# A change to a kernel

A Trainium2 kernel in raw Bass. Each change is traced through the code before it is run; then its result is given, and at the end why.

## The inputs

From the reference program:

~~~python
D_MODEL = 1024
BATCH = 1
SEQ = 1024
DEPTH = 1
CHUNK = 64
Q_BLOCK = 128
MEM_LEN = 256
POOL_WIDTH = D_MODEL
POOL_WINDOWS = (2, 4, 8, 16)
POOL_GROUPS = len(POOL_WINDOWS)
POOL_GROUP_DIM = POOL_WIDTH // POOL_GROUPS
DIFF_HEADS = 8
DIFF_HEAD_DIM = 64
DIFF_WIDTH = DIFF_HEADS * 2 * DIFF_HEAD_DIM
LAMBDA_INIT_BASE = 0.8
LAMBDA_INIT_AMP = 0.6
LAMBDA_INIT_RATE = 0.3
REL_BUCKETS = 32
REL_MAX_DIST = 128
CROSS_HEADS = 4
CROSS_HEAD_DIM = D_MODEL // CROSS_HEADS
D_FF = 4 * D_MODEL
IN_WIDTH = POOL_WIDTH + 3 * DIFF_WIDTH
EPS = 1e-6
NEG_INF = -1e30
kernel_name = "hybrid_pool_diffattn_gated_encoder"
_drawn_inputs = setup_inputs
def setup_inputs(seed: int = 0) -> dict:
    key = jax.random.key(seed)
    ks = jax.random.split(key, 32)
    f32 = jnp.float32
    def nrm(k, shape, fan_in):
        return jax.random.normal(k, shape, f32) * (fan_in ** -0.5)
    def gain(k, shape):
        return 1.0 + 0.05 * jax.random.normal(k, shape, f32)
    L = DEPTH
    return {
        "x": jax.random.normal(ks[0], (BATCH, SEQ, D_MODEL), f32),
        "mem": jax.random.normal(ks[1], (BATCH, MEM_LEN, D_MODEL), f32),
        "norm_mix_g": gain(ks[2], (L, D_MODEL)),
        "w_in": nrm(ks[3], (L, D_MODEL, IN_WIDTH), D_MODEL),
        "w_pool_group": nrm(ks[4], (L, POOL_GROUPS, POOL_GROUP_DIM, POOL_GROUP_DIM), POOL_GROUP_DIM),
        "pool_scale": gain(ks[5], (L, POOL_WIDTH)),
        "w_a_proj": nrm(ks[6], (L, POOL_WIDTH, D_MODEL), POOL_WIDTH),
        "lambda_q1": 0.1 * jax.random.normal(ks[7], (L, DIFF_HEAD_DIM), f32),
        "lambda_k1": 0.1 * jax.random.normal(ks[8], (L, DIFF_HEAD_DIM), f32),
        "lambda_q2": 0.1 * jax.random.normal(ks[9], (L, DIFF_HEAD_DIM), f32),
        "lambda_k2": 0.1 * jax.random.normal(ks[10], (L, DIFF_HEAD_DIM), f32),
        "subln_g": gain(ks[11], (L, 2 * DIFF_HEAD_DIM)),
        "rel_bias": 0.1 * jax.random.normal(ks[12], (REL_BUCKETS, DIFF_HEADS), f32),
        "w_b_proj": nrm(ks[13], (L, DIFF_WIDTH, D_MODEL), DIFF_WIDTH),
        "w_gate": nrm(ks[14], (L, D_MODEL, 2 * D_MODEL), D_MODEL),
        "b_gate": 0.01 * jax.random.normal(ks[15], (L, 2 * D_MODEL), f32),
        "w_out": nrm(ks[16], (L, D_MODEL, D_MODEL), D_MODEL),
        "norm_cross_g": gain(ks[17], (L, D_MODEL)),
        "norm_mem_g": gain(ks[18], (L, D_MODEL)),
        "w_cq": nrm(ks[19], (L, D_MODEL, D_MODEL), D_MODEL),
        "w_ckv": nrm(ks[20], (L, D_MODEL, 2 * D_MODEL), D_MODEL),
        "w_co": nrm(ks[21], (L, D_MODEL, D_MODEL), D_MODEL),
        "norm_mlp_g": gain(ks[22], (L, D_MODEL)),
        "w_ff1": nrm(ks[23], (L, D_MODEL, D_FF), D_MODEL),
        "w_ff2": nrm(ks[24], (L, D_FF, D_MODEL), D_FF),
        "final_norm_g": gain(ks[25], (D_MODEL,)),
    }
def setup_inputs(seed=0):
    import zlib
    import numpy as np
    out = dict(_drawn_inputs(seed))
    spreads = {}
    factors = {'lambda_k1': 200.0,
     'lambda_q2': 8.0,
     'lambda_k2': 8.0,
     'subln_g': 2.698,
     'b_gate': 8.0,
     'norm_cross_g': 8.0,
     'norm_mem_g': 8.0,
     'lambda_q1': 64.0,
     'norm_mlp_g': 6.488}
    for name, (base, spread) in spreads.items():
        noise = np.random.default_rng([zlib.crc32(name.encode()), seed]).standard_normal(out[name].shape)
        drawn = base * np.exp(spread * noise) if base else spread * noise
        out[name] = __import__('jax').numpy.asarray(drawn.astype(out[name].dtype))
    for name, factor in factors.items():
        out[name] = (out[name] * factor).astype(out[name].dtype)
    return out
~~~

## The kernel

This version passes the check below. Parts that the changes do not touch are left out, as marked.

~~~python
from contextlib import ExitStack
import concourse.bass as bass
from concourse import mybir
F32 = mybir.dt.float32
F32R = mybir.dt.float32r
ALU = mybir.AluOpType
ACT = mybir.ActivationFunctionType
AX = mybir.AxisListType
P = 128
S = 1024
D = 1024
KT = D // P
ST = S // P
HALF = 512
HEADS = 8
DH = 64
MEM = 256
CHEADS = 4
CDH = D // CHEADS
CSTEPS = CHEADS * ST // 2
CHUNKS = 4
GROUPS = 4
# ... lines 23 to 26 left out
BL = BW + P
ZP = 16
J_QKV = 0
J_MIXB = J_QKV + 3 * HEADS
J_U = J_MIXB + 2 * KT
J_GRP = J_U + KT
J_MIXA = J_GRP + 2
J_OUT = J_MIXA + 2 * KT
J_CQ = J_OUT + KT
J_CKV = J_CQ + KT
J_CO = J_CKV + 2 * KT
# ... lines 38 to 40 left out
H_U = 2 * J_U
H_GRP = 2 * J_GRP
H_MIXA = H_GRP + 16
H_OUT = H_MIXA + 4 * KT
H_CQ = H_OUT + 2 * KT
H_CKV = H_CQ + 2 * KT
# ... lines 47 to 50 left out
def build(nc, x, mem, norm_mix_g, w_in, w_pool_group, pool_scale, w_a_proj,
# ... lines 52 to 55 left out
    with ctx:
        origin = (nc.sbuf_base + 63) // 64 * 64
        sizes = {}
        def at(name, shape, dt, offset):
            n = 4
            for s in shape[1:]:
                n *= s
            sizes[name] = (offset, offset + n)
            return nc.alloc_sbuf_tensor_at(name, shape, dt, offset=origin + offset)
        K = 1024
        RX, RY, RR, RW, RL = 0, 64 * K, 128 * K, 160 * K, 184 * K
        XH = at("x_hi", [P, KT, S], F32R, RX)
        XL = at("x_lo", [P, KT, S], F32R, RX + 32 * K)
        YH = at("y_hi", [P, KT, S], F32R, RY)
        YL = at("y_lo", [P, KT, S], F32R, RY + 32 * K)
        XN = at("x_natural", [P, ST, D], F32, RR)
        O32 = at("attn_out", [P, HEADS, S], F32, RR)
        M32 = at("gated_sum", [P, KT, S], F32, RR)
        HT = at("residual", [P, KT, S], F32, RR)
        WR = at("w_raw", [P, 2, KT, P], F32, RW)
        WH = at("w_hi", [P, 2, KT, P], F32R, RW + 8 * K)
        WL = at("w_lo", [P, 2, KT, P], F32R, RW + 16 * K)
# ... lines 78 to 84 left out
        IDN = small("ident", [P, P])
        ONES = small("ones", [P, 8])
        CC = small("vectors", [P, 8 * KT + 1])
        GV = CC[:, 0:5 * KT].rearrange("p (i k) -> p i k", k=KT)
        PSC = CC[:, 5 * KT:6 * KT]
        BG = CC[:, 6 * KT:8 * KT]
        GSUB = small("subln", [P, 1])
        SS = small("sum_squares", [P, 8])
        VAR = small("variance", [P, 8])
        SQR = small("root", [P, 8])
        R8 = small("rstd", [P, 8])
        LAM = small("lambda_parts", [P, 8])
# ... lines 97 to 100 left out
        LFREE = o
        QA = at("q_stack", [P, 2, S], F32R, RY)
        KH = at("k_hi_twice", [P, 2, S], F32R, RY + 8 * K)
        KL = at("k_lo_twice", [P, 2, S], F32R, RY + 16 * K)
        ATH = at("probs_t_hi", [P, ST, 2 * P], F32R, RY + 24 * K)
# ... lines 106 to 109 left out
        VL = at("v_lo", [P, ST, P], F32R, LFREE + 8 * K)
        Q32 = at("q_full", [P, S], F32, LFREE)
        K32 = at("k_full", [P, S], F32, LFREE + 4 * K)
        VT = at("v_t", [P, S], F32, LFREE)
# ... lines 114 to 121 left out
        GF = at("first_gates", [P, 2, S], F32, LFREE)
        GT = at("gate_in", [P, 2, HALF], F32, LFREE)
        GS = at("gate", [P, 2, HALF], F32, LFREE + 4 * K)
        AT32 = at("gated_a", [P, 2, HALF], F32, LFREE + 8 * K)
        U32 = at("u_padded", [P, ZP + S], F32, LFREE)
# ... lines 127 to 133 stand in the diff
        CQ32 = at("cq_full", [P, 2, HALF], F32, LFREE)
        MN = at("mem_natural", [P, 2, D], F32, LFREE + 8 * K)
        MSQ = at("mem_squared", [P, D], F32, LFREE + 4 * K)
        MTH = at("mem_t_hi", [P, KT, MEM], F32R, RY)
        MTL = at("mem_t_lo", [P, KT, MEM], F32R, RY + 8 * K)
        CKH = at("ck_hi", [P, KT, MEM], F32R, RY + 16 * K)
        CKL = at("ck_lo", [P, KT, MEM], F32R, RY + 24 * K)
        CVH = at("cv_hi", [P, 2, D], F32R, RY + 32 * K)
        CVL = at("cv_lo", [P, 2, D], F32R, RY + 40 * K)
        CVT = at("cv_t", [P, KT, MEM], F32, RY + 50 * K)
        CP = at("cross_probs", [P, 2, 2 * MEM], F32, RY + 58 * K)
        PTH = at("cross_probs_t_hi", [P, 2, S], F32R, LFREE)
# ... lines 146 to 148 left out
        HG = at("h_gained", [P, KT, S], F32, RY)
# ... lines 150 to 152 left out
        row_scratch = nc.dram_tensor("row_scratch", (HEADS, BL), F32, kind="Internal").ap()
        bias_scratch = nc.dram_tensor("bias_scratch", (HEADS, P * (BL + 1)), F32, kind="Internal").ap()
        def bank(name, n=1):
            return ctx.enter_context(nc.psum_tensor(name, [P, n * 512], F32))
        G = [bank("half0"), bank("half1")]
        SC = bank("score_banks", 2)
# ... lines 159 to 164 stand in the diff
        w_loaded = [sem("w_loaded_even"), sem("w_loaded_odd")]
        w_hi_split = sem("w_hi_split")
        w_split = sem("w_split")
        half_done = sem("half_done")
        half_read = sem("half_read")
# ... lines 170 to 184 left out
        rstd_ready = sem("rstd_ready")
# ... lines 186 to 220 left out
        summed = sem("summed")
        pad_set = sem("pad_set")
        pool_step = sem("pool_step")
        pooled = sem("pooled")
# ... lines 225 to 231 stand in the diff
        acc_zeroed = sem("acc_zeroed")
        h_hi = sem("h_hi")
        h_sq = sem("h_sq")
        h_lo = sem("h_lo")
# ... lines 236 to 238 left out
        mem_loaded = sem("mem_loaded")
        mem_sq = sem("mem_sq")
        mem_scaled = sem("mem_scaled")
# ... lines 242 to 244 left out
        ck_hi = sem("ck_hi")
        cvt_ready = sem("cvt_ready")
        cv_hi = sem("cv_hi")
        cv_lo = sem("cv_lo")
# ... lines 249 to 261 left out
        e_sq = sem("e_sq")
        e_acc = sem("e_acc")
        e_gained = sem("e_gained")
        et_ready = sem("et_ready")
# ... lines 266 to 271 stand in the diff
            return w[:, c0:c0 + P].rearrange("(k p) n -> p k n", p=P)
        w_in_, w_gate_, w_out_, w_a_, w_b_ = w_in[0], w_gate[0], w_out[0], w_a_proj[0], w_b_proj[0]
        w_cq_, w_ckv_, w_co_, w1_, w2_ = w_cq[0], w_ckv[0], w_co[0], w_ff1[0], w_ff2[0]
        def pairs(p):
            return (ST - 1 - p) // 2 + 1
# ... lines 277 to 282 stand in the diff
            for t in range(4):
                sp.dma_start(XN[:, t, :], x_rows[t]).then_inc(x_loaded[t], 16)
            sp.dma_start(IDN[:], identity).then_inc(ident_loaded, 16)
            row = 0
# ... lines 287 to 291 left out
            sp.dma_start(WR[:, 0], cols(w_in_, D)).then_inc(w_loaded[0], 16)
            for t in range(4, ST):
                sp.dma_start(XN[:, t, :], x_rows[t]).then_inc(x_loaded[t], 16)
            sp.dma_start(WR[:, 1], cols(w_in_, 2 * D)).then_inc(w_loaded[1], 16)
# ... lines 296 to 301 left out
            def load_w(src, slot, t=None):
                if t is not None:
                    sp.wait_ge(w_split, t - 1)
# ... lines 305 to 309 left out
            src = row_scratch[0:1, 0:1]
# ... lines 311 to 315 left out
            def bias_view(h, p0, n, width):
                src = bias_scratch[h, P - 1 + BL * p0:P - 1 + BL * p0 + 1]
# ... lines 318 to 321 left out
            def head_loads(h, c, par):
                t = J_QKV + 3 * h
                src = row_scratch[bass.ds(h, 1), 0:1]
# ... lines 325 to 332 left out
                sp.dma_start(BT[64:128, 0:S], bias_at(h, 64, 64, S)).then_inc(bias_loaded, 16)
            def bias_at(h, p0, n, width):
                src = bias_scratch[bass.ds(h, 1), P - 1 + BL * p0:P - 1 + BL * p0 + 1]
# ... lines 336 to 340 left out
            def loop_loads(t0, n, views):
                with sp.Fori(0, n) as i:
                    for s_, v in enumerate(views(i)):
                        load_w(v, s_, t0 + 2 * i + s_)
            def c_at(w, c):
                return w[:, bass.ds(c, P)].rearrange("(k p) n -> p k n", p=P)
            for j in range(2):
                load_w(cols(w_gate_, D + j * P), j, J_MIXB + j)
            for j in range(2):
                load_w(cols(w_b_, j * P), j, J_MIXB + 2 + j)
# ... lines 351 to 362 stand in the diff
            x_cols = x[0].rearrange("(t p) d -> p t d", p=P)
            for j in range(2):
                load_w(cols(w_out_, j * P), j, J_OUT + j)
            for j in range(2):
                sp.wait_ge(summed, 2 * KT)
                sp.dma_start(XC[:, j], x_cols[:, :, j * P:(j + 1) * P]).then_inc(xcol_loaded[j], 16)
            with sp.Fori(1, KT // 2) as i:
                for j in range(2):
                    load_w(c_at(w_out_, i * 2 * P + j * P), j, J_OUT + 2 * i + j)
                    sp.wait_ge(half_done, H_OUT + 4 * i + 2 * j - 2)
                    sp.dma_start(XC[:, j], x_cols[:, :, bass.ds(i * 2 * P + j * P, P)]).then_inc(xcol_loaded[j], 16)
            loop_loads(J_CQ, KT // 2, lambda i: (c_at(w_cq_, i * 2 * P), c_at(w_cq_, i * 2 * P + P)))
            sp.wait_ge(rows_read, 2 * N_CROSS)
            for j in range(2):
                sp.dma_start(MN[:, j, :], mem[0, j * P:(j + 1) * P, :]).then_inc(mem_loaded, 16)
# ... lines 378 to 395 left out
        def _(pool):
            nc.gpsimd.memset(BT[:], 8 * NEG).then_inc(mask_set, 1)
            def split(slot, t, loaded, freed):
                pool.wait_ge(w_loaded[slot], loaded)
                if freed is not None:
                    pool.wait_ge(half_done, freed)
                own_wait(nc.gpsimd.tensor_scalar(WH[:, slot], WR[:, slot], 1.0, 1.0, ALU.mult,
                                                 ALU.mult), mask_set, 1).then_inc(w_hi_split, 1)
                pool.wait_ge(w_hi_split, t + 1)
                nc.gpsimd.tensor_tensor(WL[:, slot], WR[:, slot], WH[:, slot].bitcast(F32),
                                        ALU.subtract).then_inc(w_split, 1)
            def k_hi_copy(h):
                pool.wait_ge(w_split, 3 * h + 3)
                for m in range(2):
# ... lines 410 to 412 left out
                    own_wait(nc.gpsimd.tensor_scalar(KH[rr, m, :], KH[r, m, :].bitcast(F32), 1.0, 1.0, ALU.mult,
                                                     ALU.mult), mask_set, 1).then_inc(k_hi_copied, 1)
# ... lines 415 to 425 left out
            for t in range(3 * (HEADS - 1), 3 * HEADS):
                split(t % 2, t, 16 * (t // 2) + 16, 2 * t - 2)
            k_hi_copy(HEADS - 1)
            with pool.Fori(J_MIXB // 2, J_GRP // 2) as i:
                for j in range(2):
# ... lines 431 to 437 stand in the diff
                with pool.Fori(1, (t1 - t0) // 2) as i:
                    for j in range(2):
# ... lines 440 to 446 stand in the diff
            mm = nc.tensor.matmul
            def job_half(slot, hf, ah, al, ks=range(KT), ready=None, fresh=True):
                r = slice(hf * HALF, (hf + 1) * HALF)
                acc = G[hf][:, :]
                for k in ks:
                    if ready is not None:
                        ready(k)
                    mm(acc, WH[:, slot, k, :], ah[:, k, r], start=fresh and k == 0, stop=False)
                    mm(acc, WH[:, slot, k, :], al[:, k, r], start=False, stop=False)
                    ins = mm(acc, WL[:, slot, k, :], ah[:, k, r], start=False, stop=(k == KT - 1))
                if ks[-1] == KT - 1:
                    ins.then_inc(half_done, 1)
            def start_half(t, H):
                if t is not None:
                    pe.wait_ge(w_split, t + 1)
                if H is not None:
                    pe.wait_ge(half_read, H - 1)
            def job(slot, t, H, ah, al, ready=None):
                for hf in range(2):
                    start_half(t if hf == 0 else None, H + hf)
                    job_half(slot, hf, ah, al, ready=(lambda k, hf=hf: ready(hf, k)) if ready else None)
# ... lines 468 to 478 left out
            def x_transposes(hf, k):
# ... lines 480 to 482 left out
                for t in range(4):
# ... lines 484 to 486 left out
                    ins = nc.tensor.transpose(TB[n % 4][:, t * P:(t + 1) * P],
# ... lines 488 to 491 left out
            def rows(hf, bank=NB):
                for t in range(4):
                    ins = mm(bank[:, t * P:(t + 1) * P], R8[:, 4 * hf + t:4 * hf + t + 1].to_broadcast([P, P]),
                             IDN[:], start=True, stop=True)
                ins.then_inc(rows_ready, 1)
            def stats(sq, t0=0, n=ST):
                for t in range(n):
                    ins = mm(NB[:, t0 + t:t0 + t + 1], sq[:, t * P:(t + 1) * P], ONES[:, 0:1], start=True,
# ... lines 500 to 518 left out
            def v_transposes(h):
                pe.wait_ge(half_read, 6 * h + 6)
                pe.wait_ge(probs_t_read, 8 * h)
                for t in range(ST):
                    ins = nc.tensor.transpose(TP[:, t * P:(t + 1) * P], VT[:, t * P:(t + 1) * P], IDN[:])
                ins.then_inc(vt_ready, 1)
            def scores(h, p, m):
# ... lines 526 to 532 left out
                for c in range(0, kl, HALF):
                    w = min(HALF, kl - c)
                    mm(SC[:, c:c + w], QA[:, m, q * P:(q + 1) * P], KH[:, m, c:c + w], start=True, stop=False)
                    ins = mm(SC[:, c:c + w], QA[:, m, q * P:(q + 1) * P], KL[:, m, c:c + w],
                             start=False, stop=True)
                ins.then_inc(scores_ready, 1)
            def probs_t(h, p):
# ... lines 540 to 543 left out
                for t in range(2 * pairs(p)):
                    ins = nc.tensor.transpose(TP[:, t * P:(t + 1) * P], PM0[:, p % 3, t * P:(t + 1) * P], IDN[:])
                ins.then_inc(probs_t_ready, 1)
            def attend(h, g):
# ... lines 548 to 550 left out
                for t in range(nb):
                    mm(OP[:, 0:2 * P], VH[:, t, :], ATH[:, t, :], start=(t == 0), stop=False)
                    mm(OP[:, 0:2 * P], VH[:, t, :], ATL[:, t, :], start=False, stop=False)
                    ins = mm(OP[:, 0:2 * P], VL[:, t, :], ATH[:, t, :], start=False, stop=(t == nb - 1))
                ins.then_inc(out_ready, 1)
            def piece(par, h, i):
# ... lines 557 to 561 left out
                job_half(slot, hf, XH, XL, ks=[2 * kk, 2 * kk + 1])
            def head_norm(h, hf):
                if hf == 0:
                    pe.wait_ge(rstd_ready, h + 2)
                else:
# ... lines 567 to 573 stand in the diff
                    for _ in range(n):
                        if made < (24 if more else 16):
                            piece(par, h, made)
                            made += 1
                for p in range(ST):
# ... lines 579 to 616 left out
            job(0, J_MIXB + 2, H_MIXB + 4, YH, YL, ready=y_tile_ready)
            job(1, J_MIXB + 3, H_MIXB + 6, YH, YL)
            with pe.Fori(2, KT) as i:
                job(0, i * 2 + J_MIXB, i * 4 + H_MIXB, XH, XL)
                job(1, i * 2 + (J_MIXB + 1), i * 4 + (H_MIXB + 2), YH, YL)
            jobs(J_U, H_U, KT // 2, XH, XL)
            n = H_GRP
# ... lines 624 to 646 stand in the diff
            def out_job(slot, t, H, loaded, ready=None):
                for hf in range(2):
                    start_half(t if hf == 0 else None, H + hf)
                    if hf == 0:
                        pe.wait_ge(xcol_loaded[slot], loaded)
                    for t4 in range(4):
                        mm(G[hf][:, t4 * P:(t4 + 1) * P], XC[:, slot, 4 * hf + t4, :], IDN[:],
# ... lines 654 to 660 stand in the diff
                    out_job(j, i * 2 + (J_OUT + j), i * 4 + (H_OUT + 2 * j), i * 16 + 16)
            def normed_first_job(t, H, norm, rows0, ready, acc_count):
                start_half(t, H)
                job_half(0, 0, YH, YL, ready=lambda k: ready(0, k))
                pe.wait_ge(h_acc, acc_count)
# ... lines 666 to 668 left out
                pe.wait_ge(rstd_ready, norm)
# ... lines 670 to 672 left out
                rows(1)
            normed_first_job(J_CQ, H_CQ, N_CROSS, 2 * N_CROSS - 2, lambda hf, k: pe.wait_ge(h_lo, 2 * k + hf + 1),
                             2 * KT)
            job(1, J_CQ + 1, H_CQ + 2, YH, YL)
            with pe.Fori(1, KT // 2) as i:
# ... lines 678 to 684 stand in the diff
                for t in range(2):
                    ins = nc.tensor.transpose(TB[k % 4][:, t * P:(t + 1) * P], MN[:, t, k * P:(k + 1) * P], IDN[:])
                ins.then_inc(mt_ready, 1)
            def mem_job(slot, t, H, ready=None):
                start_half(t, H)
                for k in range(KT):
                    if ready:
                        ready(k)
                    acc = G[slot][:, 0:MEM]
                    mm(acc, WH[:, slot, k, :], MTH[:, k, :], start=(k == 0), stop=False)
                    mm(acc, WH[:, slot, k, :], MTL[:, k, :], start=False, stop=False)
                    ins = mm(acc, WL[:, slot, k, :], MTH[:, k, :], start=False, stop=(k == KT - 1))
# ... lines 697 to 715 stand in the diff
                    pe.wait_ge(cs_exp, 2 * s - 2)
                for qq in range(2):
                    q = 2 * j + qq
                    acc = SC[:, (s % 2) * HALF + qq * MEM:(s % 2) * HALF + (qq + 1) * MEM]
                    a = slice(q * P, (q + 1) * P)
                    for d in range(2):
                        kk = 2 * c + d
                        mm(acc, XH[:, kk, a], CKH[:, kk, :], start=(d == 0), stop=False)
                        mm(acc, XH[:, kk, a], CKL[:, kk, :], start=False, stop=False)
                        ins = mm(acc, XL[:, kk, a], CKH[:, kk, :], start=False, stop=(d == 1))
# ... lines 726 to 731 stand in the diff
                    for qq in range(2):
                        b = (s % 2) * HALF + t * MEM + qq * P
                        ins = nc.tensor.transpose(TP[:, b:b + P],
                                                  CP[:, s % 2, qq * MEM + t * P:qq * MEM + (t + 1) * P], IDN[:])
                ins.then_inc(cpt_ready, 1)
            def cross_out(v):
                c, hf, dt = v // 4, v // 2 % 2, v % 2
                pe.wait_ge(cpt_lo, 4 * c + 2 * hf + 2)
                pe.wait_ge(half_read, H_CA + v - 1)
                r = slice(hf * HALF, (hf + 1) * HALF)
                cc = slice((2 * c + dt) * P, (2 * c + dt + 1) * P)
                for t in range(2):
                    mm(G[v % 2][:, :], CVH[:, t, cc], PTH[:, t, r], start=(t == 0), stop=False)
                    mm(G[v % 2][:, :], CVH[:, t, cc], PTL[:, t, r], start=False, stop=False)
                    ins = mm(G[v % 2][:, :], CVL[:, t, cc], PTH[:, t, r], start=False, stop=(t == 1))
# ... lines 747 to 753 stand in the diff
                if 0 < s <= CSTEPS:
                    cross_probs_t(s - 1)
                if s >= 3:
                    cross_out(s - 3)
            jobs(J_CO, H_CO, KT // 2, XH, XL,
                 first=lambda hf, k: pe.wait_ge(half_read, H_CA + 4 * (k // 2) + 2 * hf + k % 2 + 1))
            normed_first_job(J_MLP, H_MLP, N_CROSS + 2, 2 * N_CROSS,
# ... lines 761 to 765 left out
            def down(c):
                t0 = J_MLP + KT
                h0 = H_MLP + 2 * KT
                job(0, c * 16 + t0, c * 32 + h0, XH, XL,
                    ready=lambda hf, k: pe.wait_ge(f_lo, c * 16 + (2 * k + hf + 1)))
# ... lines 771 to 785 left out
            for t in range(ST):
# ... lines 787 to 790 left out
                for k in range(KT):
                    ins = nc.tensor.transpose(b[:, k * P:(k + 1) * P], HG[:, k, t * P:(t + 1) * P], IDN[:])
                ins.then_inc(et_ready, 1)
        @block.scalar
        def _(act):
            A = nc.scalar.activation
            def root(norm):
                act.wait_ge(var_ready, norm)
                A(SQR[:], VAR[:], ACT.Sqrt).then_inc(root_ready, 1)
            for hf in range(2):
# ... lines 801 to 809 left out
                for k in range(KT):
                    act.wait_ge(xt_ready, 8 * hf + k + 1)
                    A(XH[:, k, hf * HALF:(hf + 1) * HALF], TB[k % 4], ACT.Copy,
                      scale=GV[:, 0, k:k + 1]).then_inc(xt_hi, 1)
# ... lines 814 to 878 left out
            for i in range(2):
                for hf in range(2):
                    act.wait_ge(half_read, H_MIXB + 2 * i + hf + 1)
                    g = GF[:, 1 - i, hf * HALF:(hf + 1) * HALF]
                    A(g, g, ACT.Sigmoid, bias=BG[:, KT + i:KT + i + 1]).then_inc(gate_done, 1)
            for hf in range(2):
                for k in range(KT):
# ... lines 886 to 888 left out
                    A(YH[:, k, hf * HALF:(hf + 1) * HALF], O32[:, k, hf * HALF:(hf + 1) * HALF],
                      ACT.Copy).then_inc(y_hi, 1)
            def gates(n, H, bias0):
                for hf in range(2):
                    act.wait_ge(half_read, H + hf + 1)
                    own_wait(A(GS[:, hf, :], GT[:, hf, :], ACT.Sigmoid, bias=BG[:, bass.ds(n + bias0, 1)]),
# ... lines 895 to 934 stand in the diff
                    nc.scalar.copy(CVH[:, t, r * HALF:(r + 1) * HALF],
                                   TP[:, t * HALF:(t + 1) * HALF]).then_inc(cv_hi, 1)
            def cross_probs_hi(s):
                c, j = divmod(s, 4)
                act.wait_ge(cpt_ready, s + 1)
                if c:
                    act.wait_ge(half_done, H_CA + 4 * (c - 1) + 2 * (j // 2) + 2)
                b = (s % 2) * HALF
                nc.scalar.copy(PTH[:, :, j * 2 * P:(j + 1) * 2 * P],
                               TP[:, b:b + HALF].rearrange("p (t c) -> p t c", t=2)).then_inc(cpt_hi, 1)
            for s in range(CSTEPS + 3):
                if 0 < s <= CSTEPS:
                    cross_probs_hi(s - 1)
                if s < CSTEPS:
# ... lines 949 to 951 left out
                    for qq in range(2):
                        b = (s % 2) * HALF + qq * MEM
                        A(CP[:, s % 2, qq * MEM:(qq + 1) * MEM], SC[:, b:b + MEM], ACT.Exp,
                          scale=CDH ** -0.5, bias=NM[:, s % 2, qq:qq + 1],
                          accum_out=LS[:, s % 2, qq:qq + 1]).then_inc(cs_exp, 1)
# ... lines 957 to 991 left out
        def _(dve):
            V = nc.vector
            steps = [0]
            def rstd(norm, src, count=None):
                V.tensor_scalar(VAR[:], src, 1.0 / count, EPS, ALU.mult, ALU.add).then_inc(var_ready, 1)
                dve.wait_ge(root_ready, norm)
                V.reciprocal(R8[:], SQR[:]).then_inc(rstd_ready, 1)
# ... lines 999 to 1037 left out
            def take(dst, hf, H):
                dve.wait_ge(half_done, H + hf + 1)
                V.tensor_tensor(dst, G[hf][:, :], RB[:, hf * HALF:(hf + 1) * HALF], ALU.mult).then_inc(half_read, 1)
# ... lines 1041 to 1182 left out
            def los(dst_h, dst_l, src, hi_sem, hi0, lo_sem):
                for hf in range(2):
                    for k in range(KT):
                        r = slice(hf * HALF, (hf + 1) * HALF)
                        dve.wait_ge(hi_sem, hi0 + 8 * hf + k + 1)
                        V.tensor_tensor(dst_l[:, k, r], src[:, k, r], dst_h[:, k, r].bitcast(F32),
                                        ALU.subtract).then_inc(lo_sem, 1)
            los(YH, YL, O32, y_hi, 0, y_lo)
            dve.wait_ge(y_lo, 2 * KT)
            for i in range(2):
                for hf in range(2):
                    n = 2 * i + hf
                    dve.wait_ge(gate_done, n + 1)
                    dve.wait_ge(half_done, H_MIXB + 4 + n + 1)
                    V.tensor_tensor(M32[:, i, hf * HALF:(hf + 1) * HALF], G[hf][:, :],
                                    GF[:, 1 - i, hf * HALF:(hf + 1) * HALF], ALU.mult).then_inc(half_read, 1)
            dve.wait_ge(half_read, H_MIXB + 8)
            with dve.Fori(2, KT) as i:
# ... lines 1201 to 1203 left out
                for hf in range(2):
                    dve.wait_ge(gate_done, i * 2 + hf + 1)
                    dve.wait_ge(half_done, i * 4 + (H_MIXB + 3 + hf))
                    V.tensor_tensor(M32[:, bass.ds(i, 1), hf * HALF:(hf + 1) * HALF], G[hf][:, :], GS[:, hf, :],
                                    ALU.mult).then_inc(half_read, 1)
            dve.wait_ge(half_read, H_U)
            for b in (U32, WA, WB):
# ... lines 1211 to 1221 stand in the diff
                    w = 1 << e
                    if stepn:
                        dve.wait_ge(pool_step, stepn)
                    V.tensor_tensor(dst[:, ZP:ZP + S], src[:, ZP:ZP + S], src[:, ZP - w:ZP + S - w],
                                    ALU.add).then_inc(pool_step, 1)
                    stepn += 1
                    src = dst
                w = 2 << g
                dve.wait_ge(pool_step, stepn)
# ... lines 1231 to 1263 stand in the diff
                    dve.wait_ge(half_done, i * 4 + (H_MIXA + 3 + hf))
                    dve.wait_ge(summed, i * 2 + hf)
# ... lines 1266 to 1273 stand in the diff
            def h_parts(i, n, hf, gain):
                r = slice(hf * HALF, (hf + 1) * HALF)
                dve.wait_ge(h_hi, i + 1)
                V.scalar_tensor_tensor(out=YL[:, n, r], in0=HT[:, n, r], scalar=GV[:, gain, n:n + 1],
                                       in1=YH[:, n, r].bitcast(F32), op0=ALU.mult,
                                       op1=ALU.subtract).then_inc(h_lo, 1)
# ... lines 1280 to 1282 left out
            for n in range(KT):
                for hf in range(2):
                    dve.wait_ge(half_done, H_OUT + 2 * n + hf + 1)
                    V.tensor_copy(HT[:, n, hf * HALF:(hf + 1) * HALF], G[hf][:, :]).then_inc(half_read, 1)
                    dve.wait_ge(half_read, H_OUT + 2 * n + hf + 1)
                    h_parts(2 * n + hf, n, hf, 1)
            dve.wait_ge(stats_ready, 2 * HEADS + 1)
            rstd(N_CROSS, NB[:, 0:8], D)
# ... lines 1291 to 1296 stand in the diff
                    take(CQ32[:, hf, :], hf, H_CQ + 2 * n)
                    dve.wait_ge(cq_hi, 2 * n + hf + 1)
# ... lines 1299 to 1321 stand in the diff
                    c = slice(r_ * HALF, (r_ + 1) * HALF)
                    V.tensor_tensor(CVL[:, t, c], TP[:, t * HALF:(t + 1) * HALF], CVH[:, t, c].bitcast(F32),
                                    ALU.subtract).then_inc(cv_lo, 1)
            def cross_max(s):
# ... lines 1326 to 1330 left out
                V.tensor_scalar(NM[:, s % 2, :], CMX[:, s % 2, :], -(CDH ** -0.5), None,
                                ALU.mult).then_inc(cs_neg, 1)
            def cross_norm(s):
# ... lines 1334 to 1336 left out
                for qq in range(2):
                    p = CP[:, s % 2, qq * MEM:(qq + 1) * MEM]
                    V.tensor_scalar(p, p, RL2[:, s % 2, qq:qq + 1], None, ALU.mult).then_inc(cp_ready, 1)
# ... lines 1340 to 1430 left out
N_CROSS = 2 + HEADS
def residual_static(act, A, nc, n, H, gain, c0, HT, YH, GV, SQ, half_read, h_hi, h_acc, h_sq):
    for hf in range(2):
# ... lines 1434 to 1463 left out
~~~

## The check

Each version is built for the chip and then run in the instruction-level simulator with its race detector on. The run must end, and the outputs must be finite and agree with the reference within bounds. A version can fail by a data race, a semaphore race, a deadlock, NaN or inf, wrong values, a read of memory that it has not written, or a refusal by the build. The simulator fills memory that was never written with NaN and refuses most reads of bytes that still belong to an earlier tile.

## Change 1, to the kernel above

~~~diff
--- before.py
+++ after.py
@@ -127,7 +127,6 @@
         WA = at("window_a", [P, ZP + S], F32, LFREE + 4 * K + 64)
         WB = at("window_b", [P, ZP + S], F32, LFREE + 8 * K + 128)
         PL = at("pooled", [P, S], F32, LFREE + 12 * K + 192)
-        YG = at("pool_mapped", [P, 2, S], F32, LFREE)
         XC = at("x_columns", [P, 2, ST, P], F32, LFREE)
         SQ = at("h_squared", [P, 2, HALF], F32, LFREE + 8 * K)
         ACC = at("sum_of_squares", [P, S], F32, LFREE + 12 * K)
@@ -159,6 +158,7 @@
         TP = bank("transpose_banks", 2)
         OP = bank("out_bank")
         NB = bank("stats_bank")
+        GB = [G[0][:, :], G[1][:, :], SC[:, 0:HALF], SC[:, HALF:S]]
         TB = [TP[:, 0:HALF], TP[:, HALF:S], SC[:, 0:HALF], SC[:, HALF:S]]
         def sem(name):
             return ctx.enter_context(nc.semaphore(name))
@@ -225,7 +225,6 @@
         pool_hi = sem("pool_hi")
         pool_lo = sem("pool_lo")
         yg_hi = sem("yg_hi")
-        yg_lo = sem("yg_lo")
         m_hi = sem("m_hi")
         m_lo = sem("m_lo")
         xcol_loaded = [sem("xcol_loaded_even"), sem("xcol_loaded_odd")]
@@ -266,6 +265,7 @@
         et_read = sem("et_read")
         et_read2 = sem("et_read2")
         out_stored = [sem("out_stored_even"), sem("out_stored_odd")]
+        GROUP_LOADS = 48
         N_VEC = 8
         N_CONST = 5
         def cols(w, c0):
@@ -277,6 +277,7 @@
         def block_scores(p, m):
             return PM0[:, p % 3, :] if m == 0 else PM1[:, p % 2, :]
         block = ctx.enter_context(nc.Block())
+        M_ORDER = [(hf, k) for hf in range(2) for k in range(KT - 1)] + [(0, KT - 1), (1, KT - 1)]
         @block.sync
         def _(sp):
             x_rows = x[0].rearrange("(t p) d -> t p d", p=P)
@@ -351,12 +352,12 @@
             with sp.Fori(2, KT) as i:
                 load_w(c_at(w_gate_, (i + KT) * P), 0, J_MIXB + 2 * i)
                 load_w(c_at(w_b_, i * P), 1, J_MIXB + 2 * i + 1)
-            loop_loads(J_U, KT // 2, lambda i: (c_at(w_in_, i * 2 * P), c_at(w_in_, i * 2 * P + P)))
+            loop_loads(J_U, KT // 2, lambda i: (c_at(w_in_, i * (-2 * P) + (D - P)), c_at(w_in_, i * (-2 * P) + (D - 2 * P))))
             for j in range(2):
                 sp.wait_ge(w_split, J_GRP + j - 1)
                 for gl in range(2):
                     for kt in range(2):
-                        src = w_pool_group[0, 2 * j + gl, kt * P:(kt + 1) * P, :]
+                        src = w_pool_group[0, GROUPS - 1 - 2 * j - gl, kt * P:(kt + 1) * P, :]
                         dst = WR[:, j, 4 * gl + 2 * kt:4 * gl + 2 * kt + 2, :].rearrange("p b n -> p (b n)")
                         sp.dma_start(dst, src).then_inc(w_loaded[j], 16)
             loop_loads(J_MIXA, KT, lambda i: (c_at(w_gate_, i * P), c_at(w_a_, i * P)))
@@ -431,7 +432,7 @@
                     split(j, 2 * i + j, 16 * i + 16, 4 * i + 2 * j - 2)
             for j in range(2):
                 split(j, J_GRP + j, 16 * (J_GRP // 2) + 64, H_GRP - 2 + 2 * j)
-            extra = 48
+            extra = GROUP_LOADS
             def splits(t0, t1, h0, per_job, first2):
                 for j in range(2):
                     split(j, t0 + j, 16 * (t0 // 2) + 16 + extra, first2[j])
@@ -440,7 +441,8 @@
                         split(j, t0 + 2 * i + j, i * 16 + (16 * (t0 // 2) + 16 + extra),
                               h0 + per_job * (2 * i + j - 1))
             splits(J_MIXA, J_CKV, H_MIXA, 2, (H_GRP + 8, H_GRP + 16))
-            splits(J_CKV, J_CO, H_CKV, 1, (H_CKV - 2, H_CKV))
+            for j in range(2):
+                split(j, J_CKV + j, 16 * (J_CKV // 2) + 16 + extra, H_CKV - 2 + 2 * j)
             splits(J_CO, J_END, H_CO, 2, (H_CKV + 2 * KT - 1, H_CKV + 2 * KT))
         @block.tensor
         def _(pe):
@@ -567,7 +569,7 @@
                     pe.wait_ge(rows_read, 2 * h + 3)
                 rows(hf)
             def head(h, par, first=False, more=True):
-                split = ((1, 2), (2, 1), (2, 1)) + ((1, 1),) * 4 + ((1, 0),) if more else ((1, 1),) * 6 + ((0, 0),) * 2
+                split = ((1, 2), (2, 1), (2, 1)) + ((1, 1),) * 3 + ((1, 0),) * 2 if more else ((1, 1),) * 6 + ((0, 0),) * 2
                 made = 0
                 def fill(n):
                     nonlocal made
@@ -624,23 +626,24 @@
             for j in range(2):
                 pe.wait_ge(w_split, J_GRP + j + 1)
                 for gl in range(2):
-                    g = 2 * j + gl
-                    pe.wait_ge(pool_lo, 2 * g + 2)
-                    for nt in range(2):
-                        for hf in range(2):
+                    g = GROUPS - 1 - 2 * j - gl
+                    pe.wait_ge(pool_lo, KT - 2 * g)
+                    for i in range(4):
+                        hf, nt = divmod(i, 2)
+                        if n < H_GRP + 2:
                             pe.wait_ge(half_read, n - 1)
-                            r = slice(hf * HALF, (hf + 1) * HALF)
-                            for kt in range(2):
-                                b = 4 * gl + 2 * kt + nt
-                                mm(G[hf][:, :], WH[:, j, b, :], YH[:, 2 * g + kt, r], start=(kt == 0), stop=False)
-                                mm(G[hf][:, :], WH[:, j, b, :], YL[:, 2 * g + kt, r], start=False, stop=False)
-                                ins = mm(G[hf][:, :], WL[:, j, b, :], YH[:, 2 * g + kt, r], start=False,
-                                         stop=(kt == 1))
-                            ins.then_inc(half_done, 1)
-                            n += 1
+                        elif n >= H_GRP + 4:
+                            pe.wait_ge(half_read, n - 3)
+                        r = slice(hf * HALF, (hf + 1) * HALF)
+                        for kt in range(2):
+                            b = 4 * gl + 2 * kt + nt
+                            mm(GB[i], WH[:, j, b, :], YH[:, 2 * g + kt, r], start=(kt == 0), stop=False)
+                            mm(GB[i], WH[:, j, b, :], YL[:, 2 * g + kt, r], start=False, stop=False)
+                            ins = mm(GB[i], WL[:, j, b, :], YH[:, 2 * g + kt, r], start=False, stop=(kt == 1))
+                        ins.then_inc(half_done, 1)
+                        n += 1
             job(0, J_MIXA, H_MIXA, XH, XL)
-            job(1, J_MIXA + 1, H_MIXA + 2, YH, YL,
-                ready=lambda hf, k: pe.wait_ge(yg_lo, k + 1))
+            job(1, J_MIXA + 1, H_MIXA + 2, YH, YL)
             with pe.Fori(1, KT) as i:
                 job(0, i * 2 + J_MIXA, i * 4 + H_MIXA, XH, XL)
                 job(1, i * 2 + (J_MIXA + 1), i * 4 + (H_MIXA + 2), YH, YL)
@@ -654,7 +657,7 @@
                            start=(t4 == 0), stop=False)
                     job_half(slot, hf, XH, XL, fresh=False,
                              ready=(lambda k, hf=hf: ready(hf, k)) if ready else None)
-            out_job(0, J_OUT, H_OUT, 16, ready=lambda hf, k: pe.wait_ge(m_lo, 8 * hf + k + 1))
+            out_job(0, J_OUT, H_OUT, 16, ready=lambda hf, k: pe.wait_ge(m_lo, M_ORDER.index((hf, k)) + 1))
             out_job(1, J_OUT + 1, H_OUT + 2, 16)
             with pe.Fori(1, KT // 2) as i:
                 for j in range(2):
@@ -678,7 +681,6 @@
                 for j in range(2):
                     job(j, i * 2 + (J_CQ + j), i * 4 + (H_CQ + 2 * j), YH, YL)
             pe.wait_ge(mem_scaled, 2)
-            pe.wait_ge(half_done, H_CKV)
             for k in range(KT):
                 if k >= 4:
                     pe.wait_ge(mt_lo, k - 3)
@@ -697,19 +699,23 @@
                 ins.then_inc(half_done, 1)
             mem_job(0, J_CKV, H_CKV, ready=lambda k: pe.wait_ge(mt_lo, k + 1))
             mem_job(1, J_CKV + 1, H_CKV + 1)
-            with pe.Fori(1, KT) as i:
+            def cv_transposes(r):
+                pe.wait_ge(half_read, H_CKV + KT + 4 * r + 4)
+                if r:
+                    pe.wait_ge(cv_lo, 2)
+                for k in range(4 * r, 4 * r + 4):
+                    for t in range(2):
+                        c = t * HALF + (k % 4) * P
+                        ins = nc.tensor.transpose(TP[:, c:c + P], CVT[:, k, t * P:(t + 1) * P], IDN[:])
+                ins.then_inc(cvt_ready, 1)
+            with pe.Fori(1, KT - 1) as i:
                 for j in range(2):
                     mem_job(j, i * 2 + (J_CKV + j), i * 2 + (H_CKV + j))
-            for k in range(KT):
-                if k == 0:
-                    pe.wait_ge(half_read, H_CKV + 2 * KT)
-                if k % 4 == 0 and k:
-                    pe.wait_ge(cv_lo, 2)
-                for t in range(2):
-                    c = t * HALF + (k % 4) * P
-                    ins = nc.tensor.transpose(TP[:, c:c + P], CVT[:, k, t * P:(t + 1) * P], IDN[:])
-                if k % 4 == 3:
-                    ins.then_inc(cvt_ready, 1)
+            for j in range(2):
+                mem_job(j, J_CO - 2 + j, H_CKV + 2 * KT - 2 + j)
+                if j == 0:
+                    cv_transposes(0)
+            cv_transposes(1)
             def cross_scores(s):
                 c, j = divmod(s, 4)
                 if s >= 2:
@@ -726,6 +732,8 @@
                 ins.then_inc(cs_ready, 1)
             def cross_probs_t(s):
                 pe.wait_ge(cp_ready, 2 * s + 2)
+                if s == 0:
+                    pe.wait_ge(cv_lo, 4)
                 if s >= 2:
                     pe.wait_ge(cpt_lo, s - 1)
                 for t in range(2):
@@ -747,7 +755,6 @@
                 ins.then_inc(half_done, 1)
             pe.wait_ge(half_read, H_CKV + KT)
             pe.wait_ge(cq_lo, 2 * KT)
-            pe.wait_ge(cv_lo, 4)
             for s in range(CSTEPS + 3):
                 if s < CSTEPS:
                     cross_scores(s)
@@ -895,40 +902,48 @@
                              x_sq, ST).then_inc(gate_done, 1)
             with act.Fori(2, KT) as i:
                 gates(i, i * 4 + H_MIXB, KT)
-            for k in range(KT):
-                act.wait_ge(pooled, k + 1)
+            for n, k in enumerate(reversed(range(KT))):
+                act.wait_ge(pooled, n + 1)
                 A(YH[:, k, :], PL[:], ACT.Copy).then_inc(pool_hi, 1)
-            for g in range(GROUPS):
-                act.wait_ge(half_read, H_GRP + 4 * g + 4)
-                for nt in range(2):
-                    A(YH[:, 2 * g + nt, :], YG[:, nt, :], ACT.Copy).then_inc(yg_hi, 1)
+            for n in range(4 * GROUPS):
+                g = GROUPS - 1 - n // 4
+                hf, nt = divmod(n % 4, 2)
+                act.wait_ge(half_done, H_GRP + (n | 1) + 1)
+                A(YH[:, 2 * g + nt, hf * HALF:(hf + 1) * HALF], GB[n % 4], ACT.Copy,
+                  scale=PSC[:, 2 * g + nt:2 * g + nt + 1]).then_inc(yg_hi, 1)
             with act.Fori(0, KT) as i:
                 gates(i, i * 4 + H_MIXA, 0)
-            for hf in range(2):
-                for k in range(KT):
-                    act.wait_ge(summed, 2 * KT)
-                    A(XH[:, k, hf * HALF:(hf + 1) * HALF], M32[:, k, hf * HALF:(hf + 1) * HALF],
-                      ACT.Copy).then_inc(m_hi, 1)
+            act.wait_ge(half_done, H_OUT - 2)
+            for hf, k in M_ORDER:
+                act.wait_ge(summed, 2 * k + hf + 1)
+                A(XH[:, k, hf * HALF:(hf + 1) * HALF], M32[:, k, hf * HALF:(hf + 1) * HALF],
+                  ACT.Copy).then_inc(m_hi, 1)
             for n in range(KT):
                 residual_static(act, A, nc, n, H_OUT + 2 * n, 1, 2 * n, HT, YH, GV, SQ, half_read, h_hi, h_acc, h_sq)
             root(N_CROSS)
             for n in range(KT):
+                if n == KT // 2:
+                    for t in range(2):
+                        act.wait_ge(mem_loaded, 32)
+                        if t:
+                            act.wait_ge(mem_sq, t)
+                        A(MSQ[:], MN[:, t, :], ACT.Square, accum_out=SS[:, t:t + 1]).then_inc(mem_sq, 1)
+                    root(N_CROSS + 1)
                 for hf in range(2):
                     act.wait_ge(half_read, H_CQ + 2 * n + hf + 1)
                     A(XH[:, n, hf * HALF:(hf + 1) * HALF], CQ32[:, hf, :], ACT.Copy).then_inc(cq_hi, 1)
-            for t in range(2):
-                act.wait_ge(mem_loaded, 32)
-                act.wait_ge(half_read, H_CKV)
-                if t:
-                    act.wait_ge(mem_sq, t)
-                A(MSQ[:], MN[:, t, :], ACT.Square, accum_out=SS[:, t:t + 1]).then_inc(mem_sq, 1)
-            root(N_CROSS + 1)
+            act.wait_ge(half_done, H_CKV)
             for k in range(KT):
                 act.wait_ge(mt_ready, k + 1)
                 A(MTH[:, k, :], TB[k % 4][:, 0:MEM], ACT.Copy, scale=GV[:, 2, k:k + 1]).then_inc(mt_hi, 1)
-            for k in range(KT):
+            for k in range(2 * KT):
                 act.wait_ge(half_done, H_CKV + k + 1)
-                A(CKH[:, k, :], G[k % 2][:, 0:MEM], ACT.Copy).then_inc(ck_hi, 1)
+                if k < 2 * KT - 2:
+                    t = J_CKV + k + 2
+                    act.wait_ge(w_loaded[t % 2], 16 * (t // 2) + 16 + GROUP_LOADS)
+                    A(WH[:, t % 2], WR[:, t % 2], ACT.Copy).then_inc(w_hi_split, 1)
+                if k < KT:
+                    A(CKH[:, k, :], G[k % 2][:, 0:MEM], ACT.Copy).then_inc(ck_hi, 1)
             for r in range(2):
                 act.wait_ge(cvt_ready, r + 1)
                 for t in range(2):
@@ -1211,11 +1226,11 @@
                 V.memset(b[:, 0:ZP], 0.0).then_inc(pad_set, 1)
             dve.wait_ge(pad_set, 3)
             stepn = 0
-            for k in range(KT):
+            for n, k in enumerate(reversed(range(KT))):
                 g = k // 2
                 for hf in range(2):
-                    take(U32[:, ZP + hf * HALF:ZP + (hf + 1) * HALF], hf, H_U + 2 * k)
-                dve.wait_ge(half_read, H_U + 2 * k + 2)
+                    take(U32[:, ZP + hf * HALF:ZP + (hf + 1) * HALF], hf, H_U + 2 * n)
+                dve.wait_ge(half_read, H_U + 2 * n + 2)
                 src = U32
                 for e in range(g + 1):
                     dst = (WA, WB)[e % 2]
@@ -1231,33 +1246,26 @@
                 V.tensor_tensor(src[:, ZP:ZP + 16], src[:, ZP:ZP + 16], FIX[:, g, :], ALU.mult).then_inc(pool_step, 1)
                 stepn += 1
                 dve.wait_ge(pool_step, stepn)
-                if k:
-                    dve.wait_ge(pool_lo, k)
+                if n:
+                    dve.wait_ge(pool_lo, n)
                 V.scalar_tensor_tensor(out=PL[:], in0=src[:, ZP:ZP + S], scalar=1.0 / w, in1=U32[:, ZP:ZP + S],
                                        op0=ALU.mult, op1=ALU.subtract).then_inc(pooled, 1)
-                dve.wait_ge(pool_hi, k + 1)
+                dve.wait_ge(pool_hi, n + 1)
                 V.tensor_tensor(YL[:, k, :], PL[:], YH[:, k, :].bitcast(F32), ALU.subtract).then_inc(pool_lo, 1)
             dve.wait_ge(pool_lo, KT)
-            n = H_GRP
-            for g in range(GROUPS):
-                if g:
-                    dve.wait_ge(yg_lo, 2 * g)
-                for nt in range(2):
-                    for hf in range(2):
-                        dve.wait_ge(half_done, n + 1)
-                        V.tensor_scalar(YG[:, nt, hf * HALF:(hf + 1) * HALF], G[hf][:, :],
-                                        PSC[:, 2 * g + nt:2 * g + nt + 1], None, ALU.mult).then_inc(half_read, 1)
-                        n += 1
-                for nt in range(2):
-                    k = 2 * g + nt
-                    dve.wait_ge(yg_hi, k + 1)
-                    V.tensor_tensor(YL[:, k, :], YG[:, nt, :], YH[:, k, :].bitcast(F32),
-                                    ALU.subtract).then_inc(yg_lo, 1)
-            dve.wait_ge(yg_lo, KT)
-            with dve.Fori(0, KT) as i:
+            for n in range(4 * GROUPS):
+                g = GROUPS - 1 - n // 4
+                hf, nt = divmod(n % 4, 2)
+                k, r = 2 * g + nt, slice(hf * HALF, (hf + 1) * HALF)
+                dve.wait_ge(yg_hi, n + 1)
+                V.scalar_tensor_tensor(out=YL[:, k, r], in0=GB[n % 4], scalar=PSC[:, k:k + 1],
+                                       in1=YH[:, k, r].bitcast(F32), op0=ALU.mult,
+                                       op1=ALU.subtract).then_inc(half_read, 1)
+            def take_gates(i):
                 for hf in range(2):
                     dve.wait_ge(gate_done, i * 2 + (2 * KT + hf))
                     take(GT[:, hf, :], hf, i * 4 + H_MIXA)
+            def add_gated(i):
                 for hf in range(2):
                     m_ = M32[:, bass.ds(i, 1), hf * HALF:(hf + 1) * HALF]
                     dve.wait_ge(gate_done, i * 2 + (2 * KT + hf + 1))
@@ -1266,8 +1274,20 @@
                     V.tensor_tensor(AT32[:, hf, :], G[hf][:, :], GS[:, hf, :], ALU.mult).then_inc(half_read, 1)
                     dve.wait_ge(half_read, i * 4 + (H_MIXA + 3 + hf))
                     V.tensor_tensor(m_, m_, AT32[:, hf, :], ALU.add).then_inc(summed, 1)
-            dve.wait_ge(summed, 2 * KT)
-            los(XH, XL, M32, m_hi, 0, m_lo)
+            def m_lo_part(n):
+                hf, k = M_ORDER[n]
+                r = slice(hf * HALF, (hf + 1) * HALF)
+                dve.wait_ge(m_hi, n + 1)
+                V.tensor_tensor(XL[:, k, r], M32[:, k, r], XH[:, k, r].bitcast(F32), ALU.subtract).then_inc(m_lo, 1)
+            with dve.Fori(0, KT - 1) as i:
+                take_gates(i)
+                add_gated(i)
+            take_gates(KT - 1)
+            for n in range(2 * KT - 2):
+                m_lo_part(n)
+            add_gated(KT - 1)
+            for n in range(2 * KT - 2, 2 * KT):
+                m_lo_part(n)
             V.memset(ACC[:], 0.0).then_inc(acc_zeroed, 1)
             dve.wait_ge(acc_zeroed, 1)
             dve.wait_ge(m_lo, 2 * KT)
@@ -1291,6 +1311,13 @@
             rows(N_CROSS)
             dve.wait_ge(rows_read, 2 * N_CROSS)
             for n in range(KT):
+                if n == KT // 2 + 1:
+                    dve.wait_ge(mem_sq, 2)
+                    rstd(N_CROSS + 1, SS[:], D)
+                    dve.wait_ge(rstd_ready, N_CROSS + 1)
+                    for t in range(2):
+                        V.tensor_scalar(MN[:, t, :], MN[:, t, :], R8[:, t:t + 1], None,
+                                        ALU.mult).then_inc(mem_scaled, 1)
                 for hf in range(2):
                     if n:
                         dve.wait_ge(cq_lo, 2 * n + hf - 1)
@@ -1299,23 +1326,24 @@
                     r = slice(hf * HALF, (hf + 1) * HALF)
                     V.tensor_tensor(XL[:, n, r], CQ32[:, hf, :], XH[:, n, r].bitcast(F32),
                                     ALU.subtract).then_inc(cq_lo, 1)
-            dve.wait_ge(mem_sq, 2)
-            rstd(N_CROSS + 1, SS[:], D)
-            dve.wait_ge(rstd_ready, N_CROSS + 1)
-            for t in range(2):
-                V.tensor_scalar(MN[:, t, :], MN[:, t, :], R8[:, t:t + 1], None, ALU.mult).then_inc(mem_scaled, 1)
             for k in range(KT):
                 dve.wait_ge(mt_hi, k + 1)
                 V.scalar_tensor_tensor(out=MTL[:, k, :], in0=TB[k % 4][:, 0:MEM], scalar=GV[:, 2, k:k + 1],
                                        in1=MTH[:, k, :].bitcast(F32), op0=ALU.mult,
                                        op1=ALU.subtract).then_inc(mt_lo, 1)
-            for k in range(KT):
-                dve.wait_ge(ck_hi, k + 1)
-                V.tensor_tensor(CKL[:, k, :], G[k % 2][:, 0:MEM], CKH[:, k, :].bitcast(F32),
-                                ALU.subtract).then_inc(half_read, 1)
-            for k in range(KT):
-                dve.wait_ge(half_done, H_CKV + KT + k + 1)
-                V.tensor_copy(CVT[:, k, :], G[k % 2][:, 0:MEM]).then_inc(half_read, 1)
+            for k in range(2 * KT):
+                if k >= KT:
+                    dve.wait_ge(half_done, H_CKV + k + 1)
+                    V.tensor_copy(CVT[:, k - KT, :], G[k % 2][:, 0:MEM]).then_inc(half_read, 1)
+                if k < 2 * KT - 2:
+                    t = J_CKV + k + 2
+                    dve.wait_ge(w_hi_split, t + 1)
+                    V.tensor_tensor(WL[:, t % 2], WR[:, t % 2], WH[:, t % 2].bitcast(F32),
+                                    ALU.subtract).then_inc(w_split, 1)
+                if k < KT:
+                    dve.wait_ge(ck_hi, k + 1)
+                    V.tensor_tensor(CKL[:, k, :], G[k % 2][:, 0:MEM], CKH[:, k, :].bitcast(F32),
+                                    ALU.subtract).then_inc(half_read, 1)
             for r_ in range(2):
                 for t in range(2):
                     dve.wait_ge(cv_hi, 2 * r_ + t + 1)
~~~

### Trace

1. Hunks in order.
 - YG (LFREE) removed.
 - GB names four banks: G[0], G[1] and the two SC halves.
 - Semaphore yg_lo removed; GROUP_LOADS = 48; M_ORDER added.
 - SP: U loads and pool-group loads reversed.
 - Pool: CKV splits cut to two jobs.
 - PE: `split` tuple in head; group matmuls over GB; yg_lo ready removed; OUT readiness by M_ORDER; a half_done wait removed; cv_transposes moved among the mem jobs; cv_lo wait moved.
 - ACT: reversed pool casts, YH from PSUM, M_ORDER casts, memory squares and root moved inside the CQ loop, WH splits added to the CKV loop.
 - DVE: reversed pooling, YL from PSUM, gates divided into take_gates and add_gated, memory rstd moved inside the CQ loop, WL splits added.

2. Numbers. KT = 8, so J_MIXB = 24, J_U = 40, J_GRP = 48, J_MIXA = 50, J_OUT = 66, J_CQ = 74, J_CKV = 82, J_CO = 98. H_U = 80, H_GRP = 96, H_MIXA = 112, H_OUT = 144, H_CQ = 160, H_CKV = 176. N_CROSS = 10.

3. Reversed U. SP loads columns D-P, D-2P at i = 0 and P, 0 at i = 3, so job n carries k = 7-n. DVE takes H_U + 2n for that k, with g = k//2. ACT writes YH[:, k] in the same reversed order. Group weights use g = 3-2j-gl, and PE uses the same g. `pe.wait_ge(pool_lo, KT - 2 * g)` gives 2 for g = 3 (k = 7 and 6 done) and 8 for g = 0. The indices agree.

4. Group matmuls. Does a write to a GB bank meet an unread result? At n = 96 and 97 the waits are half_read 95 and 96, the last U takes. At 98 and 99 the banks are SC, last used by the heads; nothing printed touches SC between. At n = 100 the wait is half_read 97, the DVE read of GB[0]. At 111 it is 108, the read of n = 107. Each bank is reused only after its reader.

5. In-place YH. ACT at n = 0 waits half_done 98, meaning both nt results of hf 0 are finished, before it writes YH[:, 2g, 0:512], which those two matmul groups read. At n = 2 it waits 100, covering hf 1. DVE writes YL after yg_hi, hence later still. ACT moves to bank n+1 while DVE reads bank n; those are different banks, so the PSUM page's collision rule is not met. For DVE, in0 in PSUM with in1 in SBUF is one PSUM tensor input, which is legal. The scale `PSC[...]` is a [P,1] operand.

6. The removed yg_lo ready. Job MIXA+1 starts at H = 114 and waits half_read 113, beyond the 112 that the last YL write brings. All YL writes come first, and each follows its YH write through yg_hi. Covered by `pe.wait_ge(half_read, H - 1)`.

7. M_ORDER. The first 14 entries are k = 0..6 for hf 0, then for hf 1; the last two are k = 7. ACT first waits half_done 142, after which MIXA job i = 7 slot 0 has finished reading XH and XL. Entry 0 waits summed 1; entry 13 (hf 1, k = 6) waits 14, supplied by the Fori over 0..6. DVE does take_gates(7), bringing half_read to 142, which ACT's gates(7) needs before its casts. Then come m_lo 1..14, add_gated(7), and the last two. No cycle: job i = 7 slot 1 needs only half_read 141 and 142.

8. Head `split` tuple. The sums change, but lines 579 on that use them are left out; no finding can rest there.

9. The CQ loop on ACT. The lines are:
 `if n == KT // 2:` ... squares ... `root(N_CROSS + 1)`, and after it `A(XH[:, n, ...], CQ32[:, hf, :], ACT.Copy).then_inc(cq_hi, 1)`.
 The root is `act.wait_ge(var_ready, norm)` and then the Sqrt. Trips n = 0..3 give cq_hi = 8. At n = 4 ACT does the squares and then waits var_ready >= 11 before any cast of n = 4.

10. Can the squares themselves run? MN is loaded after the CQ loads. The last, t = 81, waits w_split 80, meaning job 79 is split, which is freed by CQ job n = 3. That job needs half_read only up to 166, and DVE reaches it with ACT's first trips. So mem_loaded reaches 32 and mem_sq reaches 2; the squares close, leaving the root.

11. Who raises var_ready to 11? The only increment printed is in `rstd`: `V.tensor_scalar(VAR[:], ...).then_inc(var_ready, 1)`. The norms are numbered 1 for x, 2..9 for the heads (`rstd_ready, h + 2`), 10 = N_CROSS and 11 for the memory. `dve.wait_ge(root_ready, norm)` ties each to its own count, so var_ready stands at 10 after `rstd(N_CROSS, NB[:, 0:8], D)`. The eleventh increment is `rstd(N_CROSS + 1, SS[:], D)`, which the change places under `if n == KT // 2 + 1`, that is n = 5.

12. DVE at n = 4, hf = 0 takes CQ32 and then runs `dve.wait_ge(cq_hi, 2 * n + hf + 1)` = 9. Only ACT raises cq_hi in the printed code, and it stands at 8. The ninth comes after ACT's root. So DVE waits for cq_hi 9 before it reaches n = 5, and ACT waits for var_ready 11 before it issues cast 9. Each engine issues its own stream in order, so nothing passes the blocked wait. This is a cycle on every schedule.

13. Could a different placement save it? Had the root followed the casts of n = 4, cq_hi would reach 10 and DVE would arrive at n = 5. The printed indentation puts root inside the `if`, ahead of the `for hf` loop. The cycle stands.

14. The remaining places. Pool's WH for t = 83 waits half_done 176, while ACT's WH for t = 84 waits half_done 177 and its load, which waits w_split 83. Job 0 (t = 82) does not need the split of 83. So Pool's `wait_ge(w_hi_split, 84)` can be met by ACT's increment. The same happens at the end: Pool's t = 98 is freed by half_done 191, job 14, which does not need ACT's WH for t = 97, and DVE's wait for 98 can be met by Pool. These are possible semaphore races, but they lie beyond the CQ loop.

15. Weighing. The wait cycle between ACT at the CQ trip n = 4 and DVE at the same trip is certain and comes before any CKV work. The shared w_hi_split and w_split increments would be a semaphore race if that part were reached. The earlier hunks close on their waits. The forecast is a deadlock, with ACT on var_ready 11 and DVE on cq_hi 9.

Verdict before the run: it deadlocks (chance of passing: 3 in 100).

### Result

The version deadlocked.

~~~text
DeadlockException: Deadlock detected!
simulate(): machine quiescent with 50 timeline(s) still parked — deadlock:
  core 0 I-4088: parked on SemWait { wait: SyncWait { sync_type: semaphore, id: 105, ant_name: Some("half_read"), wait_mode: sem_ge_reg, wait_value: None, wait_reg: Some("PE_tmp_4085") }, receive_overhead_ns: 29 }
  core 0 I-4105: park
~~~

## Trying a fix

Steps 9 to 12 found this cycle. The message, cut at I-4105, shows PE on half_read through a register, likely behind DVE in CQ. ACT's memory root must follow cast n = 4. Step 14's shared split counters also need handover waits between Pool and ACT with DVE.

~~~diff
--- before.py
+++ after.py
@@ -444,4 +444,5 @@
             for j in range(2):
                 split(j, J_CKV + j, 16 * (J_CKV // 2) + 16 + extra, H_CKV - 2 + 2 * j)
+            pool.wait_ge(w_split, J_CO)
             splits(J_CO, J_END, H_CO, 2, (H_CKV + 2 * KT - 1, H_CKV + 2 * KT))
         @block.tensor
@@ -929,4 +930,5 @@
                             act.wait_ge(mem_sq, t)
                         A(MSQ[:], MN[:, t, :], ACT.Square, accum_out=SS[:, t:t + 1]).then_inc(mem_sq, 1)
+                if n == KT // 2 + 1:
                     root(N_CROSS + 1)
                 for hf in range(2):
@@ -941,4 +943,6 @@
                 if k < 2 * KT - 2:
                     t = J_CKV + k + 2
+                    if k == 0:
+                        act.wait_ge(w_split, J_CKV + 2)
                     act.wait_ge(w_loaded[t % 2], 16 * (t // 2) + 16 + GROUP_LOADS)
                     A(WH[:, t % 2], WR[:, t % 2], ACT.Copy).then_inc(w_hi_split, 1)
~~~

ACT now brings cq_hi to 10 before its root, so DVE reaches n = 5 and raises var_ready to 11. The waits for w_split 84 and 98 need only Pool's split of 83 and DVE's split of 97, neither of which depends on anything that the waiting engine issues after its wait, so they order both handovers without a new cycle. The remaining risk is a fault later in the cross attention, behind left-out lines, that the deadlock hid. Chance of passing: 83 in 100.

The patched version passed the check.

The pass shows that the three hunks together bring no fault that the simulator finds; the patched version was not run on a chip. The moved root is what removes the cycle, since the other two hunks only add waits and cannot free a blocked engine. The printed part of the message names neither ACT's nor DVE's wait; the code and this pass bear the cycle out. The two handover waits passed only together with the moved root, so neither is proven alone. They give up some overlap of Pool's splits with those of ACT and DVE. "ACT's memory root must follow cast n = 4" is too strong: moving DVE's `rstd` block to `n == KT // 2` would also remove the cycle.

## Why change 1 failed

Two in-order streams may not each wait on an increment that the other issues only after its own blocked wait. The rule follows from the order of the code. The Trainium skill's architecture overview gives each engine its own instruction stream, synchronised only by semaphores, so a chip would hang too (not run). Before the change, `root` and `rstd` for the memory both followed the whole CQ loop, so every cast was already issued.

The trace in hindsight. The forecast before the run was right, and steps 9 to 12 decided it.

Steps 14 and 15 named a second fault, semaphore races on w_hi_split and w_split. The counts recompute: Pool's t = 83 waits for w_hi_split 84, which ACT's t = 84 could supply. DVE's t = 97 waits for 98, which Pool's t = 98 could supply. An increment that a wait did not count, but that can meet it in place of a counted one, as with the +1 increments here, races when it is ordered neither after the wait nor after the increments counted. The deadlock comes first, so no run shows these races. The patched version orders both handovers by `act.wait_ge(w_split, J_CKV + 2)` at k = 0 and `pool.wait_ge(w_split, J_CO)`.

Step 8 left the `split` tuple open because its uses are left out. The patched version keeps that tuple and passes, which settles it for the simulator.

To carry over. When a handshake such as var_ready and root_ready is moved inside a loop that already trades another semaphore between the same two engines, place both halves on the loop's trips and count that semaphore at each. A wait one trip ahead of its partner can close a cycle.
